# A change to a kernel

A Trainium2 kernel in raw Bass. Each change is traced through the code before it is run; then its result is given, and at the end why.

## The inputs

From the reference program:

~~~python
D_MODEL = 1024
BATCH = 1
SEQ = 512
DEPTH = 2
CHUNK = 64
N_MIXERS = 2
N_A = (DEPTH + 1) // 2
N_B = DEPTH // 2
D_RNN = D_MODEL
RG_BLOCKS = 4
RG_BW = D_RNN // RG_BLOCKS
CONV_W = 4
RG_C = 8.0
SB_HEADS = 16
SB_HEAD_DIM = D_MODEL // SB_HEADS
Q_BLOCK = 128
D_FF = int(math.ceil(8 * D_MODEL / 3 / 256) * 256)
RMS_EPS = 1e-6
DEPTH_2 = 1
GRID_W = 64
HEAD_DIM = 64
NA_HEADS = 8
NA_KH_MAX = 8
NA_KW = 16
NA_QBLK = 16
NA_BAND = 2 * NA_KW
NA_W = NA_HEADS * HEAD_DIM
GQA_HEADS = 8
GQA_KV_HEADS = 2
GQA_QBLK = 128
ROPE_THETA = 10000.0
GQA_Q_W = GQA_HEADS * HEAD_DIM
GQA_KV_W = GQA_KV_HEADS * HEAD_DIM
MEM_TOKENS = 256
MEM_HEADS = 4
MEM_HEAD_DIM = 128
MEM_W = MEM_HEADS * MEM_HEAD_DIM
N_BRANCH = 3
BRANCH_WIDTH = 512
GATE_W = N_BRANCH * D_MODEL
IN_W = 3 * NA_W + GQA_Q_W + 2 * GQA_KV_W + MEM_W + GATE_W
N_EXPERTS = 16
EC_CAPACITY_FACTOR = 2
D_FF_EXPERT = 1024
LN_EPS = 1e-5
DN_ALPHA = (2 * DEPTH_2) ** 0.25
DN_BETA = (8 * DEPTH_2) ** -0.25
NEG_INF = -1e30
def setup_inputs(seed=0):
    out = dict(first_inputs(seed))
    for name, value in second_inputs(seed + 1).items():
        if name != "x":
            out[name + "_2"] = value
    return out
def setup_inputs(seed=0):
    import zlib
    import numpy as np
    out = dict(_drawn_inputs(seed))
    spreads = {}
    factors = {'norm_mix_g': 2.92,
     'a_b_r': 8.0,
     'a_b_i': 8.0,
     'b_gate_2': 8.0,
     'na_rpb_2': 29.273,
     'gqa_q_gain_2': 8.0,
     'gqa_k_gain_2': 8.0,
     'ln2_b_2': 2.75}
    for name, (base, spread) in spreads.items():
        noise = np.random.default_rng([zlib.crc32(name.encode()), seed]).standard_normal(out[name].shape)
        drawn = base * np.exp(spread * noise) if base else spread * noise
        out[name] = __import__('jax').numpy.asarray(drawn.astype(out[name].dtype))
    for name, factor in factors.items():
        out[name] = (out[name] * factor).astype(out[name].dtype)
    return out
~~~

## The kernel

This version passes the check below. Parts that the changes do not touch are left out, as marked.

~~~python
import math
from collections import namedtuple
from contextlib import ExitStack
import numpy as np
import concourse.bass as bass
from concourse import mybir
F = mybir.dt.float32
R = mybir.dt.float32r
B16 = mybir.dt.bfloat16
ALU = mybir.AluOpType
ACT = mybir.ActivationFunctionType
AX = mybir.AxisListType
T = 512
D = 1024
DC = 8
# ... lines 16 to 23 left out
NE = 16
# ... lines 25 to 38 left out
NVEC = _at
# ... lines 40 to 53 left out
    def did(self, *event):
        self.n += self.step
        self.at[event] = self.n
        return self.sem, self.step
# ... lines 58 to 63 left out
class Order:
    def __init__(self):
        self.steps, self.units, self.groups = [], [], {}
        self.bank, self.before = {}, {}
        self.free, self.freed = list(range(8)), {}
    def add(self, *step):
        self.steps.append(step)
    def claim(self, *key):
        b = self.free.pop(0)
        self.bank[key], self.before[key] = b, self.freed.get(b)
    def release(self, key, signal, *event):
        b = self.bank[key]
        assert b not in self.free
        self.freed[b] = (signal, event)
        self.free.append(b)
# ... lines 79 to 99 left out
    def lin_steps(self, key, units, rhs, done, fresh=False, n=T, size=4):
# ... lines 101 to 264 left out
    for half in range(2):
# ... lines 266 to 282 left out
def sb_order(o):
    def project():
        for c in range(DC):
            for i in range(3):
                def done(c=c, i=i):
# ... lines 288 to 297 left out
        for c in range(0, DC, 2):
            def done(c=c):
# ... lines 300 to 338 left out
        o.freed[b] = ("soft", ("t", DC - 1, b // 3))
# ... lines 340 to 352 left out
def mixer2_order(o):
# ... lines 354 to 367 left out
        o.bank[key], o.before[key] = b, obank[b]
# ... lines 369 to 374 left out
    def gate(g, d, size=4):
        def done():
# ... lines 377 to 380 left out
    def branch(g, d, size=4):
        def done():
# ... lines 383 to 390 left out
    def mem_query(h):
        def done():
# ... lines 393 to 457 left out
    def rope(name, tile, size=4):
        def done():
# ... lines 460 to 481 left out
    def values_gq():
        def done():
# ... lines 484 to 533 left out
    def na_pair(c):
        def project():
            for i, name in enumerate(("nq", "nk", "nv")):
                def done(name=name):
# ... lines 538 to 596 left out
        o.freed[b] = obank[b]
# ... lines 598 to 602 left out
    for tb in range(4):
# ... lines 604 to 607 left out
    for k in range(DC):
        us.append(o.unit("w2o", (slice(None), slice(None), k), 8))
        o.add("split", us[k] + AHEAD)
        if k < 5:
            o.add("mix", k, us[k], range(4))
    return us
def experts_order(o, us):
    def block(tb, *between):
        for k in range(5, DC):
            o.add("mix", k, us[k], (tb,))
            for f, a in between:
                if a == k:
                    f()
        for h in range(2):
            o.add("stat", 0, tb, h)
        o.add("norm", 0, tb)
        for h in range(2):
            o.release(("mix", tb, h), *(("lnx", "x", 0, tb), ("ln", "x", 0, tb))[h])
    def turned(tb):
        def run():
            for h in range(2):
                o.claim("xt", tb, h)
            o.add("x_turn", tb)
# ... lines 631 to 661 stand in the diff
    o.add("topk")
    o.release(("aft",), "route", "out", 0)
    o.claim("least")
    o.add("least")
    o.claim("pos")
    o.add("warm", 1, 2)
    o.add("places")
    o.add("warm", 2, 5)
    o.release(("warm",), "ex", "warm", 2)
    o.release(("least",), "route", "chosen")
    o.release(("pos",), "route", "pq")
    def gather(q, d):
        o.claim("ga", q, d)
        o.add("gather", q, d)
        o.release(("ga", q, d), "xs", q, d)
    def scatter(i, *tbs):
        for tb in tbs:
# ... lines 679 to 682 left out
    def back(c):
        if c == 0:
            o.add("ident")
        if c:
            o.claim("xb", c - 1)
            o.add("back_turn", c - 1)
            o.release(("xb", c - 1), "xup", "back", c - 1)
        if c < DC:
            o.claim("xr", c)
            o.add("back", c)
            o.release(("xr", c), "back", c)
    def carry(tb, *halves):
        for h in halves:
            o.claim("fin", tb, h)
            o.add("carry", tb, h)
    for i in range(8):
        q = i // 2
        for n in range(4):
            o.claim("h", i, n)
# ... lines 702 to 716 stand in the diff
            elif i == 7 and k >= 5 and k < 7:
                carry(k - 5, 0, 1)
            elif i == NBACK:
                back(k)
        if i == NBACK:
            back(DC)
# ... lines 723 to 730 left out
        if i % 2 == 0:
            o.claim("gw", q)
# ... lines 733 to 740 left out
        for half in range(2):
# ... lines 742 to 756 left out
        for tb in tbs:
# ... lines 758 to 766 left out
    for tb in range(3):
# ... lines 768 to 792 left out
    for tb in range(4):
# ... lines 794 to 799 left out
    for half in range(2):
# ... lines 801 to 812 left out
def program(nc, I, OUT, plan, stop=None):
    o = whole_order()
    S = {}
    with ExitStack() as ctx:
        def sb(name, shape, dt=F, cx=None):
            return (cx or ctx).enter_context(nc.sbuf_tensor(name, shape, dt))
# ... lines 819 to 821 left out
        PS = ctx.enter_context(nc.psum_tensor("PS", [128, 8, 512], F))
        X = sb("X", [128, DC, T])
        V = sb("V", [128, NVEC])
        C = sb("C", [128, NCST])
        LC = sb("LC", [128, 16])
        WRT = sb("WRT", [128, DC, NE])
# ... lines 828 to 834 stand in the diff
        SQ = sb("SQ", [128, 2, T], F, dense)
        SA = sb("SA", [128, T], F, dense)
        HH = sb("HH", [128, DC, T], R, dense)
        HL = sb("HL", [128, DC, T], R, dense)
        RAW = [sb(f"RAW{i}", [128, 1024], F, dense) for i in range(NRAW)]
        WH = [sb(f"WH{i}", [128, 1024], R, dense) for i in range(NSPL)]
# ... lines 841 to 843 left out
        pa = ExitStack()
        S0 = sb("S0", [128, DC, T], F, pa)
        pa.close()
# ... lines 847 to 854 left out
        pa = ExitStack()
# ... lines 856 to 882 left out
        pa = ExitStack()
# ... lines 884 to 907 left out
        pa.close()
        GH = sb("GH", [128, DC, T], R, ph)
        GL = sb("GL", [128, DC, T], R, ph)
# ... lines 911 to 913 left out
        pa = ExitStack()
        XF = sb("XF", [128, 4, D], F, pa)
        pa.close()
        XL = sb("XL", [128, 4, D], R, px)
        early = [sb(f"SL{i}", [128, 2048], F, px) for i in range(3)]
        XH = sb("XH", [128, 4, D], R, px)
        pa = ExitStack()
        WK = sb("WK", [64, 256], F, pa)
# ... lines 922 to 928 stand in the diff
        TH = sb("TH", [NE, 1], F, pa)
        pa.close()
        XS = sb("XS", [128, DC, 256], F, px)
        PE = sb("PE", [128, 4, 256], R, px)
        HG = [sb("HG", [128, 512], F, px)[:, :], C[:, CST["ones"] + 2048:CST["ones"] + 2560]]
        HT = [t.rearrange("p (c n) -> p c n", n=128) for t in HG]
# ... lines 935 to 938 left out
        x_slots = [X[:, 4 * i:4 * i + 4, :].rearrange("p c t -> p (c t)") for i in range(2)]
        pa = ExitStack()
        once = [sb("SL16", [128, 2048], F, pa)]
        pa.close()
        YOH = sb("YOH", [128, D], R, px)
        YOL = sb("YOL", [128, D], R, px)
        GT = [sb(f"GT{i}", [128, T], R, px) for i in range(2)]
# ... lines 946 to 949 left out
        SD = sb("SD", [128, 3, 4], F, px)
# ... lines 951 to 960 left out
        lin, red, att, tr, ex = (signal(n) for n in ("lin", "red", "att", "tr", "ex"))
        whs, hi, sq, root, gate, soft, prob, turn, silu, yout, xnat, lnx = (signal(n) for n in (
            "whs", "hi", "sq", "root", "gate", "soft", "prob", "turn", "silu", "yout", "xnat", "lnx"))
        wlo, summed, lo, rsv, scaled, conv, xup, turned, stick, smax, masked, gated, roped, route, xs, mul, ln = (
# ... lines 965 to 967 left out
        def vec(n, i=0):
            return V[:, VEC[n] + i:VEC[n] + i + 1]
        def cst(n, a=0, w=128):
            return C[:, CST[n] + a:CST[n] + a + w]
        ident, ones, bones, anti = cst("ident"), cst("ones"), cst("bones"), cst("anti")
# ... lines 973 to 979 left out
        RQ = {f"q{c}": AF[:, 8 * (c % 2):8 * (c % 2) + 8] for c in range(4)}
# ... lines 981 to 983 left out
        def rows(tb, h):
            return X[:, 4 * h:4 * h + 4, 128 * tb:128 * tb + 128]
        def bank(*key):
            return PS[:, o.bank[key], :]
# ... lines 988 to 995 left out
        def freed(*key):
            name, event = o.before[key]
            return S[name](*event)
# ... lines 999 to 1148 left out
        def act_program(e):
            for c in range(DC):
                e.dma_start(X[:, c, :], I["x"][:, c, :]).then_inc(*d_x[c].did())
            for kind, *a in o.steps:
# ... lines 1153 to 1178 left out
                elif kind == "taps":
# ... lines 1180 to 1184 left out
                    e.activation(XC[s][:, :], XB[p][:, 4:T + 4], ACT.Identity, bias=vec("cb", c),
                                 scale=vec("cw", 24 + c)).then_inc(*gate.did("tap", c))
# ... lines 1187 to 1200 left out
                elif kind == "sigmoid":
# ... lines 1202 to 1205 left out
                    e.activation(RI[p][:, w, :], bank("ri", n, p, w), ACT.Sigmoid,
                                 bias=vec(("br", "bi")[w], 2 * n + p)).then_inc(*gate.did("ri", n, p, w))
# ... lines 1208 to 1265 left out
                elif kind == "gate2":
                    g, d = a
                    G = ACC[:, d, :] if g == 2 else GX[:, d % 2, :]
# ... lines 1269 to 1315 left out
                elif kind == "gqa_score":
# ... lines 1317 to 1319 left out
                    for y in range(2):
                        if 4 * c + u >= 2:
                            e.wait_ge(*tr("gt2", *divmod(4 * c + u - 2, 4), y))
                        e.activation(PG[2 * k + y][:, :], bank("gs", c, u, y), ACT.Exp, bias=SM[:, 8 * k + 2 + y:8 * k + 3 + y],
                                     scale=RQ[f"q{c}"][:, 2 * u + y:2 * u + y + 1], accum_out=SM[:, 8 * k + 4 + y:8 * k + 5 + y]).then_inc(
# ... lines 1325 to 1331 left out
                elif kind == "gqa_values":
                    c, u = a
                    if u == 3:
                        e.wait_ge(*att("go", c, 3))
                        e.activation(YP[1][:, 0, c, :], bank("go", c), ACT.Copy).then_inc(*hi.did("b", 4 + c))
# ... lines 1337 to 1350 left out
                elif kind == "na_values":
                    c, u = a
                    if u == 3:
                        e.wait_ge(*att("no", c, 3))
                        e.activation(by_row(YP[0][:, 0, c, :]), by_column(bank("no", c)), ACT.Copy).then_inc(*hi.did("b", c))
                elif kind == "merged":
                    d, = a
                    e.wait_ge(*gated("acc", d))
                    e.activation(GH[:, d, :], ACC[:, d, :], ACT.Copy, scale=0.5).then_inc(*hi.did("g", d))
                elif kind == "stat":
                    n, tb, h = a
                    if h == 0:
                        continue
                    e.wait_ge(*ln("var", n, tb))
                    e.activation(SD[:, 0, tb:tb + 1], MV[:, tb, 1:2], ACT.Sqrt, bias=vec("eps", 1)).then_inc(
                        *lnx.did("sd", n, tb))
# ... lines 1367 to 1389 stand in the diff
                    if i:
                        e.wait_ge(*tr("ht", i - 1, n))
                    if i == NBACK:
                        e.wait_ge(*tr("xb", DC - 2 + n))
                    e.activation(HG[n], bank("h", i, n), ACT.Silu).then_inc(*silu.did(i, n))
                elif kind == "scatter_t":
                    q, j = a
                    if q:
                        e.wait_ge(*ex("sc", 2 * (q - 1) + j, 3, 1))
                    e.wait_ge(*tr("gt", "e", q, j))
                    e.activation(GT[j][:, :], bank("gt", "e", q, j), ACT.Copy).then_inc(*turn.did("gt", q, j))
# ... lines 1401 to 1403 left out
                elif kind == "y_out":
                    i, n = a
                    e.wait_ge(*ex("y", i, n))
                    e.wait_ge(*xs("gw", i // 2))
                    if i:
                        e.wait_ge(*ex("sc", i - 1, 3, 1))
                    e.activation(YOH[:, 512 * n:512 * n + 512], bank("y", i, n), ACT.Copy, scale=GA[:, i:i + 1]).then_inc(
                        *hi.did("y2", i, n))
                elif kind == "ident":
                    e.activation(IR[:, :], ident, ACT.Copy).then_inc(*hi.did("ident"))
                elif kind == "back":
                    c, = a
                    e.wait_ge(*ex("xr", c))
                    e.wait_ge(*(tr("xb", c - 2) if c >= 2 else tr("ht", NBACK - 1, 1)))
                    if c == 0:
                        e.wait_ge(*xs("alpha"))
                    e.activation(HG[c % 2], bank("xr", c), ACT.Identity,
                                 bias=LC[:, 8 + c:9 + c], scale=LC[:, c:c + 1]).then_inc(*back.did(c))
                elif kind == "halves":
                    tb, = a
                    for h in range(2):
                        e.wait_ge(*xup("sc", 6, tb, h))
                        e.activation(XH[:, tb, 512 * h:512 * h + 512].rearrange("p (c t) -> p c t", c=4), rows(tb, h),
                                     ACT.Copy).then_inc(*hi.did("sum", tb, h))
                elif kind == "out" and a[1] % 4 == 0:
                    half, c = a
                    e.wait_ge(*tr("ot", half, c))
                    for y in range(2):
                        e.activation(X[:, c + y, 256 * half:256 * half + 256], bank("ot", half, c)[:, 256 * y:256 * y + 256],
                                     ACT.Identity, bias=vec("l2b", c + y), scale=vec("l2g", c + y)).then_inc(
# ... lines 1434 to 1447 left out
        def dve_scaled(e, dst, src, done, event, m=1.0, r=None):
# ... lines 1449 to 1468 left out
        def dve_program(e):
            for kind, *a in o.steps:
# ... lines 1471 to 1546 left out
                elif kind == "add_x":
                    key, c, m = a
                    e.wait_ge(*lin(*o.last(key)))
                    if m == 1.0:
                        e.tensor_tensor(X[:, c, :], X[:, c, :], bank(*key), ALU.add).then_inc(*xup.did(*key))
# ... lines 1552 to 1554 left out
                elif kind == "swiglu":
# ... lines 1556 to 1559 left out
                    e.wait_ge(*scaled("u", l, i))
# ... lines 1561 to 1563 left out
                elif kind == "sb_consts":
                    e.tensor_copy(IB[:, 0:128], ident).then_inc(*stick.did("ident"))
                    e.tensor_copy(IB[:, 128:256], cst("nmask")).then_inc(*stick.did("consts"))
# ... lines 1567 to 1570 left out
                elif kind == "vn":
                    c, = a
                    e.wait_ge(*tr("vn", c))
                    e.tensor_copy(VN[c % 2][:, :], bank("vn", c)).then_inc(*turned.did("vn", c))
                elif kind == "stick":
                    c, p = a
                    e.wait_ge(*soft("p", c, p))
                    for i in range(4):
                        back = ZP[p][:, OFF[3 - i]:OFF[3 - i] + WID[3 - i]][:, ::-1]
                        e.tensor_tensor_scan(back, ones[:, 0:1].to_broadcast([128, WID[3 - i]]), back, 0.0, ALU.mult,
                                             ALU.add).then_inc(*stick.did("s", c, p, i))
                elif kind == "weigh":
                    c, p = a
                    e.wait_ge(*stick("s", c, p, 3))
                    e.tensor_tensor(ZP[p][:, :], heads_bank(p)[:, 0:1280], ZP[p][:, :], ALU.subtract).then_inc(
                        *stick.did("e", c, p))
                elif kind == "heads":
                    c, = a
                    dve_low(e, OL[:, c, :], bank("val", c), OH[:, c, :], "o", c)
                elif kind == "m2_consts":
                    for n, (a0, w) in enumerate(((0, 512), (512, 256))):
                        e.wait_ge(*red("mask", n))
# ... lines 1593 to 1599 stand in the diff
                        gated.also("mask", n)
                    e.tensor_reduce(SM[:, 0:1], cst("swap"), AX.X, ALU.add).then_inc(*roped.did("sign"))
                    e.wait_ge(*roped("sign"))
                    e.tensor_scalar(cst("sin", 0, 512), cst("sin", 0, 512), SM[:, 0:1], -1.0, ALU.mult, ALU.mult).then_inc(
                        *roped.did("signed"))
                    e.tensor_scalar(HB[:, :], V[:, VEC["bg"]:VEC["bg"] + 24], 0.5, None, ALU.mult).then_inc(*gated.did("hb"))
                    e.tensor_scalar(LC[:, 0:8], V[:, VEC["gfin"]:VEC["gfin"] + 8], ALPHA, None, ALU.mult).then_inc(
                        *gated.did("gfin"))
                elif kind == "final_x":
                    c, = a
                    if c == 0:
                        e.wait_ge(*gated("gfin"))
                    e.scalar_tensor_tensor(out=X[:, c, :], in0=X[:, c, :], scalar=LC[:, c:c + 1], in1=RS[:, :],
# ... lines 1613 to 1621 left out
                elif kind == "mk":
                    h, = a
                    e.wait_ge(*lin(*o.last(("mk", h))))
                    e.tensor_copy(MKV[:, h, 0, :], bank("mk", h)[:, 0:256]).then_inc(*scaled.did("mk", h))
                elif kind == "mv_out":
                    t, = a
                    e.wait_ge(*lin("mv", t))
                    e.tensor_copy(MKV[:, :, 1, 128 * t:128 * t + 128],
                                  bank("mv", t).rearrange("p (h n) -> p h n", h=4)).then_inc(*turned.did("mv", t))
                elif kind == "natural":
                    key, = a
                    e.wait_ge(*tr(*key))
                    if key[0] == "vgn":
                        e.tensor_copy(VG, bank(*key)).then_inc(*turned.did(*key))
                    else:
                        _, c, j = key
                        e.tensor_copy(NV[c % 2][:, 512 * j:512 * j + 512], bank(*key)).then_inc(*turned.did(*key))
                elif kind == "gate2":
                    g, d = a
                    G = ACC[:, d, :] if g == 2 else GX[:, d % 2, :]
# ... lines 1642 to 1646 left out
                elif kind == "branch":
                    g, d = a
                    G = ACC[:, d, :] if g == 2 else GX[:, d % 2, :]
# ... lines 1650 to 1737 left out
                elif kind == "nv":
                    c, = a
                    if c:
                        e.wait_ge(*tr("nvn", c - 1, 1))
# ... lines 1742 to 1768 left out
                elif kind == "stat":
                    n, tb, h = a
                    e.wait_ge(*(ex("sc", 7, tb, h) if n else lin("mix", tb, h)))
                    e.bn_stats(BN[:, tb, h, :], bank(("mix", "fin")[n], tb, h)).then_inc(*ln.did("stat", n, tb, h))
                    if h == 0:
                        continue
                    e.wait_ge(*ln("stat", n, tb, 1))
                    e.bn_aggr(MV[:, tb, :], BN[:, tb, :, :]).then_inc(*ln.did("var", n, tb))
                elif kind == "norm":
                    n, tb = a
                    r = SD[:, 1, tb:tb + 1]
                    e.wait_ge(*lnx("sd", n, tb))
                    e.reciprocal(r, SD[:, 0, tb:tb + 1]).then_inc(*ln.did("rs", n, tb))
                    e.wait_ge(*ln("rs", n, tb))
                    e.tensor_scalar(SD[:, 2, tb:tb + 1], MV[:, tb, 0:1], r, -1.0, ALU.mult, ALU.mult).then_inc(
# ... lines 1784 to 1790 stand in the diff
                    e.wait_ge(*ln("shift", 1, tb))
                    e.tensor_scalar(XF[:, tb, 512:1024], bank("fin", tb, 1), SD[:, 1, tb:tb + 1], SD[:, 2, tb:tb + 1],
# ... lines 1793 to 1819 stand in the diff
                    e.reciprocal(m4, m4).then_inc(*route.did("div"))
                    e.wait_ge(*route("div"))
                    for j in range(2):
                        e.tensor_tensor(AP2[:, :, j, 0:NE], lg[:, 2 * j:2 * j + 2], bc[:, 2 * j:2 * j + 2],
                                        ALU.mult).then_inc(*route.did("padded", j))
                    e.wait_ge(*route("padded", 1))
                    e.tensor_tensor(lg, lg, bc, ALU.mult).then_inc(*route.did("af"))
                elif kind == "topk":
                    e.wait_ge(*tr("aft"))
                    for i in range(CAP // 8):
# ... lines 1830 to 1832 left out
                        best = T8[:, 1 + 8 * i:9 + 8 * i]
                        e.max(best, left).then_inc(*route.did("top", i))
                        e.wait_ge(*route("top", i))
# ... lines 1836 to 1838 left out
                    e.tensor_copy(TB[:, :], T8[32:32 + NE, ::-1]).then_inc(*route.did("back"))
                    e.wait_ge(*route("back"))
                    e.tensor_tensor(TB[:, :], TB[:, :], T8[0:NE, :], ALU.min).then_inc(*route.did("pairs"))
                    e.wait_ge(*route("pairs"))
                    e.tensor_reduce(TH[:, :], TB[:, :], AX.X, ALU.max).then_inc(*route.did("least"))
                elif kind == "upto":
                    e.wait_ge(*wlo("u", nu - 1))
                    e.tensor_tensor(UT[:, 0:128], ident, cst("tri"), ALU.is_ge).then_inc(*gated.did("upto", "tri"))
                    e.tensor_copy(UT[:, 128:256], ones).then_inc(*gated.did("upto"))
                elif kind == "places":
# ... lines 1849 to 1851 left out
                    e.wait_ge(*tr("least"))
                    e.tensor_tensor(ch[:, 0], af, least, ALU.is_gt).then_inc(*route.did("above"))
                    e.tensor_tensor(ch[:, 1], af, least, ALU.is_equal).then_inc(*route.did("chosen"))
                    e.wait_ge(*ex("pos"))
# ... lines 1856 to 1892 left out
                    e.tensor_scalar(LC[:, 8:16], V[:, VEC["l1b"]:VEC["l1b"] + 8], ALPHA, None, ALU.mult).then_inc(
                        *xs.did("alpha"))
# ... lines 1895 to 1927 left out
        def pe_tiles(e, key, k0, k1):
            g, k = o.groups[key], 0
            out = bank(*key)[:, 0:g.n]
            for u, first, nt, ends in g.units:
                wh, wl = WH[u % NSPL], WL[u % NSPL]
                for t in range(nt):
                    if k0 <= k < k1:
# ... lines 1935 to 1938 left out
                        xh, xl = pe_operand(e, g, key, g.k0 + k)
# ... lines 1940 to 1979 left out
        def pe_turn(e, key, parts):
            for j, src in enumerate(parts):
                m = e.transpose(bank(*key)[:, 128 * j:128 * j + 128], src, ident)
                if j == len(parts) - 1:
                    m.then_inc(*tr.did(*key))
        def pe_program(e):
            for kind, *a in o.steps:
# ... lines 1987 to 2004 left out
                elif kind == "gates":
# ... lines 2006 to 2008 left out
                    for p in range(2):
                        for w in range(2):
# ... lines 2011 to 2013 left out
                            for k in range(2):
# ... lines 2015 to 2017 left out
                                ws = slice(128 * m, 128 * m + 128)
# ... lines 2019 to 2021 left out
                            i.then_inc(*lin.did("ri", n, p, w))
                    lin.also("u", u)
                elif kind == "m2_consts":
                    for n, (a0, w) in enumerate(((0, 512), (512, 256))):
                        if o.before[(("mask",), ("mask2",))[n]]:
                            e.wait_ge(*freed(("mask", "mask2")[n]))
# ... lines 2028 to 2035 stand in the diff
                    z = c % 2
                    e.wait_ge(*freed("vn", c))
                    e.wait_ge(*scaled("qkv", c, 2))
                    pe_turn(e, ("vn", c), [QK[z][:, 2, 128 * j:128 * j + 128] for j in range(4)])
                elif kind == "scores":
                    c, before = a
# ... lines 2042 to 2049 left out
                    e.wait_ge(*scaled("qkv", c, 1))
# ... lines 2051 to 2062 left out
                elif kind == "turn_w":
# ... lines 2064 to 2069 left out
                    m.then_inc(*tr.did("w", c, p))
                elif kind == "values":
# ... lines 2072 to 2074 left out
                    e.wait_ge(*turned("vn", c))
# ... lines 2076 to 2193 left out
                elif kind == "na_values":
                    c, u = a
                    if u == 0:
                        e.wait_ge(*freed("no", c))
                        e.wait_ge(*turned("nvn", c, 1))
# ... lines 2199 to 2206 left out
                elif kind == "residual":
                    for tb in range(4):
                        for h in range(2):
                            if o.before["mix", tb, h]:
                                e.wait_ge(*freed("mix", tb, h))
                            for c in range(4):
                                if tb == 0:
                                    e.wait_ge(*xup("final", 4 * h + c))
                                e.matmul(bank("mix", tb, h)[:, 128 * c:128 * c + 128], rows(tb, h)[:, c, :], ident,
                                         start=c == 0, stop=False, is_transpose=True, skip_group_check=True)
                elif kind == "mix":
# ... lines 2218 to 2222 left out
                    for tb in tbs:
                        xh, xl = (G[:, k, 128 * tb:128 * tb + 128] for G in (GH, GL))
                        for h in range(2):
                            out, cols = bank("mix", tb, h), slice(512 * h, 512 * h + 512)
                            e.matmul(out, xh, wh[:, cols], start=False, stop=False, skip_group_check=True)
                            e.matmul(out, xh, wl[:, cols], start=False, stop=False, skip_group_check=True)
                            m = e.matmul(out, xl, wh[:, cols], start=False, stop=k == DC - 1, skip_group_check=True)
                            if k == DC - 1:
                                m.then_inc(*lin.did("mix", tb, h))
                        if k < DC - 1 and tb == 3:
# ... lines 2233 to 2256 stand in the diff
                        e.wait_ge(*freed("warm"))
                        e.wait_ge(*hi("xh", 0))
                    for i in range(n):
                        m = e.matmul(bank("warm"), XH[:, 0, 0:128], XH[:, 0, 0:512], start=True, stop=True)
# ... lines 2261 to 2272 stand in the diff
                    e.wait_ge(*freed("aft"))
                    e.wait_ge(*route("padded", 1))
                    for x in range(2):
                        m = e.transpose(bank("aft")[0:64, 128 * x:128 * x + 128],
                                        AP2[:, x, :, :].rearrange("p j n -> p (j n)"), ident)
                    m.then_inc(*tr.did("aft"))
                elif kind == "least":
                    e.wait_ge(*freed("least"))
                    e.wait_ge(*route("least"))
                    e.transpose(bank("least")[:, 0:NE], TH[:, :].to_broadcast([NE, 128]), ident[0:NE, 0:NE]).then_inc(
                        *tr.did("least"))
                elif kind == "places":
                    e.wait_ge(*freed("pos"))
                    e.wait_ge(*gated("upto"))
# ... lines 2287 to 2289 left out
                    e.matmul(bank("pos")[:, 0:128], UT[:, 0:128], CH[:, :], start=True, stop=False, skip_group_check=True)
                    for j in range(1, 4):
                        e.matmul(pos[:, :, 16 * j:64], UT[:, 128:256], ch[:, :, 0:64 - 16 * j], start=False, stop=False,
                                 skip_group_check=True)
# ... lines 2294 to 2297 left out
                    m.then_inc(*ex.did("pos"))
                elif kind == "gather":
# ... lines 2300 to 2303 left out
                    for tb in range(4):
# ... lines 2305 to 2308 left out
                        cols = slice(128 * d, 128 * d + 128)
                        e.matmul(bank("ga", q, d)[:, 0:256], XH[:, tb, cols], PE[:, tb, :], start=tb == 0, stop=False)
                        m = e.matmul(bank("ga", q, d)[:, 0:256], XL[:, tb, cols], PE[:, tb, :], start=False, stop=tb == 3)
                    m.then_inc(*ex.did("ga", q, d))
                elif kind == "up":
# ... lines 2314 to 2322 left out
                    for n in range(4):
                        for e2 in range(2):
                            x0 = (2 * (i % 2) + e2) * 64
# ... lines 2326 to 2380 left out
                elif kind == "scatter":
# ... lines 2382 to 2390 left out
                    hot, cols = GT[i % 2][:, 128 * tb:128 * tb + 128], slice(512 * h, 512 * h + 512)
# ... lines 2392 to 2394 left out
                elif kind == "back":
# ... lines 2396 to 2399 left out
                    for tb in range(4):
                        out, cols = bank("xr", c)[:, 128 * tb:128 * tb + 128], slice(128 * c, 128 * c + 128)
# ... lines 2402 to 2409 left out
                elif kind == "carry":
                    tb, h = a
                    out, cols = bank("fin", tb, h), slice(512 * h, 512 * h + 512)
# ... lines 2413 to 2450 left out
    half = 32
# ... lines 2452 to 2468 left out
def _layout(a):
    f = {k: np.asarray(v) for k, v in a.items()}
    col = lambda v: np.ascontiguousarray(v.reshape(-1, 128).T)
    vec = np.zeros((128, NVEC), np.float32)
# ... lines 2473 to 2491 left out
    rows = lambda m: np.ascontiguousarray(m.T.reshape(-1, 128, m.shape[0]).transpose(1, 0, 2))
# ... lines 2493 to 2541 left out
~~~

## The check

Each version is built for the chip and then run in the instruction-level simulator with its race detector on. The run must end, and the outputs must be finite and agree with the reference within bounds. A version can fail by a data race, a semaphore race, a deadlock, NaN or inf, wrong values, a read of memory that it has not written, or a refusal by the build. The simulator fills memory that was never written with NaN and refuses most reads of bytes that still belong to an earlier tile.

## Change 1, to the kernel above

~~~diff
--- before.py
+++ after.py
@@ -631,31 +631,29 @@
             o.release(("xt", tb, 0), "xnat", tb)
             o.release(("xt", tb, 1), "route", "xt", tb)
         return run
-    def logits(tb, a=0, b=DC):
-        return lambda: o.add("logits", tb, a, b)
     o.add("upto")
     block(0)
     block(1)
     turned(0)()
     o.claim("lg", 0)
     block(2, (turned(1), 7))
-    block(3, (logits(0), 5), (turned(2), 6))
-    logits(1)()
-    logits(2, 0, 4)()
+    block(3, (turned(2), 6))
+    for tb in range(3):
+        o.add("logits", tb)
     turned(3)()
-    logits(2, 4, DC)()
     o.add("evict_lg", 0, 3)
-    o.release(("lg", 0), "route", "lt", 2)
+    o.release(("lg", 0), "xnat", "lt")
     o.claim("lg", 3)
-    logits(3)()
+    o.add("logits", 3)
     o.add("evict_lg", 3, 4)
-    o.release(("lg", 3), "route", "lt", 3)
+    o.release(("lg", 3), "route", "lt")
     o.claim("lgt")
     o.add("turn_lg", 0, 3)
     o.add("turn_lg", 3, 4)
     o.claim("warm")
     o.add("affinity")
-    o.release(("lgt",), "route", "lg")
+    o.add("xh_last")
+    o.release(("lgt",), "route", "sub")
     o.claim("aft")
     o.add("turn_af")
     o.add("warm", 0, 30)
@@ -702,15 +700,15 @@
         if i == 0:
             o.add("one_hot", 0)
             gather(0, 0)
-            gather(0, 1)
         for k in range(8):
             o.add("up", i, k)
             if i % 2 and i < 7 and k % 2:
                 gather(q + 1, k - 1)
                 gather(q + 1, k)
-            if i == 0 and k % 2 == 0 and k < 6:
-                gather(0, k + 2)
-                gather(0, k + 3)
+            if i == 0 and k % 2 == 0:
+                gather(0, k + 1)
+                if k < 6:
+                    gather(0, k + 2)
             if i == 7 and 1 <= k < 5:
                 scatter(6, k - 1)
                 o.add("halves", k - 1)
@@ -828,7 +826,8 @@
         AF = sb("AF", [128, 4 * NE])
         PO = sb("PO", [128, 4 * NE])
         SM = sb("SM", [128, 16])
-        LB = sb("LB", [128, 16])
+        PICK = sb("PICK", [128, 16])
+        LV = sb("LV", [128, 1])
         dense = ExitStack()
         RS = sb("RS", [128, T], F, dense)
         ST = sb("ST", [128, T], F, dense)
@@ -922,7 +921,7 @@
         UT = sb("UT", [128, 256], R, pa)
         CH = sb("CH", [128, 8 * NE], R, pa)
         PQ = sb("PQ", [128, 8 * NE], F, pa)
-        LT = sb("LT", [NE, T], F, pa)
+        LT = sb("LT", [128, T], F, pa)
         AP2 = sb("AP2", [128, 2, 2, 32], F, pa)
         T8 = sb("T8", [64, CAP + 1], F, pa)
         TB = sb("TB", [NE, CAP + 1], F, pa)
@@ -1367,23 +1366,39 @@
                 elif kind == "norm":
                     n, tb = a
                     e.wait_ge(*ln("shift", n, tb))
-                    e.activation(XF[:, tb, 0:512], bank(("mix", "fin")[n], tb, 0), ACT.Identity,
+                    first = 256 if (n, tb) == (0, 3) else 0
+                    if first:
+                        e.activation(XF[:, tb, 0:first], bank("mix", tb, 0)[:, 0:first], ACT.Identity,
+                                     bias=SD[:, 2, tb:tb + 1], scale=SD[:, 1, tb:tb + 1]).then_inc(*lnx.did("x", n, tb, "half"))
+                    e.activation(XF[:, tb, first:512], bank(("mix", "fin")[n], tb, 0)[:, first:512], ACT.Identity,
                                  bias=SD[:, 2, tb:tb + 1], scale=SD[:, 1, tb:tb + 1]).then_inc(*lnx.did("x", n, tb))
                     if n and tb % 2 == 0:
                         e.activation(XF[:, tb, 512:1024], bank("fin", tb, 1), ACT.Identity, bias=SD[:, 2, tb:tb + 1],
                                      scale=SD[:, 1, tb:tb + 1]).then_inc(*lnx.did("x", 1, tb, 1))
                 elif kind == "x_turn":
                     tb, = a
+                    turned_x = bank("xt", tb, 0).rearrange("p (c t) -> p c t", c=4)
+                    if tb == 3:
+                        e.wait_ge(*tr("xt", 3, "half"))
+                        e.activation(rows(3, 0)[:, 0:2], turned_x[:, 0:2], ACT.Copy).then_inc(*xnat.did(3, "half"))
+                        e.wait_ge(*tr("xt", 3, 0))
+                        e.activation(rows(3, 0)[:, 2:4], turned_x[:, 2:4], ACT.Copy).then_inc(*xnat.did(3))
+                        continue
                     e.wait_ge(*tr("xt", tb, 0))
-                    e.activation(rows(tb, 0), bank("xt", tb, 0).rearrange("p (c t) -> p c t", c=4), ACT.Copy).then_inc(
-                        *xnat.did(tb))
+                    e.activation(rows(tb, 0), turned_x, ACT.Copy).then_inc(*xnat.did(tb))
                     e.wait_ge(*ln("x", 0, tb))
                     if tb == 0:
                         e.wait_ge(*wlo("u", nu - 1))
                     e.activation(XH[:, tb, :], XF[:, tb, :], ACT.Copy).then_inc(*hi.did("xh", tb))
+                elif kind == "evict_lg" and a[0] == 0:
+                    e.wait_ge(*ex("lg", 2))
+                    e.activation(LT[:, 0:384], bank("lg", 0)[:, 0:384], ACT.Identity, bias=LV[:, :]).then_inc(*xnat.did("lt"))
                 elif kind == "affinity":
                     e.wait_ge(*route("sub"))
                     e.activation(AF[:, :], AF[:, :], ACT.Exp).then_inc(*prob.did("route"))
+                elif kind == "xh_last":
+                    e.wait_ge(*ln("x", 0, 3))
+                    e.activation(XH[:, 3, :], XF[:, 3, :], ACT.Copy).then_inc(*hi.did("xh", 3))
                 elif kind == "silu":
                     i, n = a
                     e.wait_ge(*ex("h", i))
@@ -1593,7 +1608,15 @@
                         e.tensor_copy(cst("mask", a0, w), bank(("mask", "mask2")[n])[:, 0:w]).then_inc(
                             *gated.did("mask", n, "copy"))
                         if n == 1:
-                            e.tensor_copy(LB[:, :], bank("mask2")[:, 256:272]).then_inc(*gated.did("lb"))
+                            e.memset(LV[:, :], 0.0).then_inc(*gated.did("lv"))
+                            e.wait_ge(*gated("lv"))
+                            e.tensor_copy(LV[0:NE, :], bank("mask2")[0:NE, 256:257]).then_inc(*gated.did("lb"))
+                            for g in range(1, 4):
+                                if g > 1:
+                                    e.wait_ge(*gated("pick", g - 1))
+                                b = 32 * g + 16 * (g % 2)
+                                e.tensor_tensor(PICK[:, :], PICK[:, :] if g > 1 else cst("ident", 0, 16),
+                                                cst("ident", b, 16), ALU.add).then_inc(*gated.did("pick", g))
                             e.tensor_tensor(WRT[:, :, :], WRT[:, :, :],
                                             V[:, VEC["l1g"]:VEC["l1g"] + DC].unsqueeze(2).to_broadcast([128, DC, NE]),
                                             ALU.mult).then_inc(*scaled.did("router"))
@@ -1784,7 +1807,11 @@
                         *ln.did("shift", n, tb))
                     if n == 0:
                         e.wait_ge(*ln("shift", 0, tb))
-                        e.tensor_scalar(XF[:, tb, 512:1024], bank("mix", tb, 1), r, SD[:, 2, tb:tb + 1],
+                        first = 256 if tb == 3 else 0
+                        if first:
+                            e.tensor_scalar(XF[:, tb, 512:512 + first], bank("mix", tb, 1)[:, 0:first], r, SD[:, 2, tb:tb + 1],
+                                            ALU.mult, ALU.add).then_inc(*ln.did("x", 0, tb, "half"))
+                        e.tensor_scalar(XF[:, tb, 512 + first:1024], bank("mix", tb, 1)[:, first:512], r, SD[:, 2, tb:tb + 1],
                                         ALU.mult, ALU.add).then_inc(*ln.did("x", 0, tb))
                 elif kind == "norm_right":
                     tb, = a
@@ -1793,27 +1820,29 @@
                                     ALU.mult, ALU.add).then_inc(*ln.did("x", 1, tb))
                 elif kind == "x_turn":
                     tb, = a
-                    e.wait_ge(*tr("xt", tb, 1))
-                    e.tensor_copy(rows(tb, 1), bank("xt", tb, 1).rearrange("p (c t) -> p c t", c=4)).then_inc(
-                        *route.did("xt", tb))
-                elif kind == "evict_lg":
-                    t0, t1 = a
-                    e.wait_ge(*ex("lg", t1 - 1))
-                    cols = slice(128 * t0, 128 * t1)
-                    e.tensor_copy(LT[:, cols], bank("lg", t0)[0:NE, cols]).then_inc(*route.did("lt", t1 - 1))
-                    if t0 == 0:
+                    turned_x = bank("xt", tb, 1).rearrange("p (c t) -> p c t", c=4)
+                    if tb == 3:
+                        e.wait_ge(*tr("xt", 3, "half"))
+                        e.tensor_copy(rows(3, 1)[:, 0:2], turned_x[:, 0:2]).then_inc(*route.did("xt", 3, "half"))
+                        e.wait_ge(*tr("xt", 3, 1))
+                        e.tensor_copy(rows(3, 1)[:, 2:4], turned_x[:, 2:4]).then_inc(*route.did("xt", 3))
                         e.memset(AP2[:, :, :, :], 0.0).then_inc(*route.did("pad"))
                         e.memset(T8[:, 0:1], 4.0).then_inc(*route.did("top"))
+                        continue
+                    e.wait_ge(*tr("xt", tb, 1))
+                    e.tensor_copy(rows(tb, 1), turned_x).then_inc(*route.did("xt", tb))
+                elif kind == "evict_lg" and a[0] == 3:
+                    e.wait_ge(*ex("lg", 3))
+                    e.tensor_scalar(LT[:, 384:512], bank("lg", 3)[:, 384:512], LV[:, :], None, ALU.add).then_inc(
+                        *route.did("lt"))
                 elif kind == "affinity":
                     lg = AF[:, :].rearrange("p (a e) -> p a e", a=4)
                     m4, bc = SM[:, 0:4], SM[:, 0:4].unsqueeze(2).to_broadcast([128, 4, 16])
+                    given = bank("lgt")[:, 0:64].rearrange("p (a e) -> p a e", a=4)
                     e.wait_ge(*ex("lgt"))
-                    e.tensor_tensor(lg, bank("lgt")[:, 0:64].rearrange("p (a e) -> p a e", a=4),
-                                    LB[:, :].unsqueeze(1).to_broadcast([128, 4, 16]), ALU.add).then_inc(*route.did("lg"))
-                    e.wait_ge(*route("lg"))
-                    e.tensor_reduce(m4, lg, AX.X, ALU.max).then_inc(*route.did("max"))
+                    e.tensor_reduce(m4, given, AX.X, ALU.max).then_inc(*route.did("max"))
                     e.wait_ge(*route("max"))
-                    e.tensor_tensor(lg, lg, bc, ALU.subtract).then_inc(*route.did("sub"))
+                    e.tensor_tensor(lg, given, bc, ALU.subtract).then_inc(*route.did("sub"))
                     e.wait_ge(*prob("route"))
                     e.tensor_reduce(m4, lg, AX.X, ALU.add).then_inc(*route.did("sum"))
                     e.wait_ge(*route("sum"))
@@ -2028,8 +2057,8 @@
                         m = e.matmul(bank(("mask", "mask2")[n])[:, 0:w], anti, cst("mask", a0, w), start=True, stop=True)
                         if n == 1:
                             for c in range(DC):
-                                m = e.matmul(bank("mask2")[:, 256:272], vec("l1b", c).to_broadcast([128, 128]),
-                                             WRT[:, c, :], start=c == 0, stop=c == DC - 1, skip_group_check=True)
+                                m = e.matmul(bank("mask2")[0:NE, 256:257], WRT[:, c, :], vec("l1b", c),
+                                             start=c == 0, stop=c == DC - 1, skip_group_check=True)
                         m.then_inc(*red.did("mask", n))
                 elif kind == "vn":
                     c, = a
@@ -2233,24 +2262,42 @@
                             m.then_inc(*lin.did("u", u))
                 elif kind == "x_turn":
                     tb, = a
+                    if tb == 3:
+                        e.wait_ge(*freed("xt", 3, 0))
+                        e.wait_ge(*freed("xt", 3, 1))
+                        e.wait_ge(*lnx("x", 0, 3, "half"))
+                        e.wait_ge(*ln("x", 0, 3, "half"))
+                        for c in (0, 1, 4, 5):
+                            m = e.transpose(bank("xt", 3, c // 4)[:, 128 * (c % 4):128 * (c % 4) + 128],
+                                            XF[:, 3, 128 * c:128 * c + 128], ident)
+                        m.then_inc(*tr.did("xt", 3, "half"))
+                        for h in range(2):
+                            e.wait_ge(*(ln if h else lnx)("x", 0, 3))
+                            for c in (4 * h + 2, 4 * h + 3):
+                                m = e.transpose(bank("xt", 3, h)[:, 128 * (c % 4):128 * (c % 4) + 128],
+                                                XF[:, 3, 128 * c:128 * c + 128], ident)
+                            m.then_inc(*tr.did("xt", 3, h))
+                        continue
                     for h in range(2):
                         e.wait_ge(*freed("xt", tb, h))
                         e.wait_ge(*(ln if h else lnx)("x", 0, tb))
                         pe_turn(e, ("xt", tb, h), [XF[:, tb, 512 * h + 128 * c:512 * h + 128 * c + 128] for c in range(4)])
                 elif kind == "logits":
-                    tb, c0, c1 = a
+                    tb, = a
                     if tb % 3 == 0:
                         e.wait_ge(*freed("lg", tb))
-                    e.wait_ge(*scaled("router"))
-                    for c in range(c0, c1):
-                        if c == 0:
-                            e.wait_ge(*xnat(tb))
-                        elif c == 4:
-                            e.wait_ge(*route("xt", tb))
-                        m = e.matmul(bank("lg", tb // 3 * 3)[0:NE, 128 * tb:128 * tb + 128], WRT[:, c, :], X[:, c, 128 * tb:128 * tb + 128],
-                                     start=c == 0, stop=c == DC - 1, skip_group_check=True)
-                    if c1 == DC:
-                        m.then_inc(*ex.did("lg", tb))
+                    if tb == 0:
+                        e.wait_ge(*scaled("router"))
+                    for r in range(2):
+                        part = (tb, "half") if (tb, r) == (3, 0) else (tb,)
+                        e.wait_ge(*xnat(*part))
+                        e.wait_ge(*route("xt", *part))
+                        for c in (2 * r, 2 * r + 1, 2 * r + 4, 2 * r + 5):
+                            g = 2 * (c // 4) + c % 2
+                            m = e.matmul(bank("lg", tb // 3 * 3)[32 * g:32 * g + 32, 128 * tb:128 * tb + 128],
+                                         WRT[:, c - c % 2:c - c % 2 + 2, :].rearrange("p c n -> p (c n)"),
+                                         X[:, c, 128 * tb:128 * tb + 128], start=r == 0, stop=r == 1, skip_group_check=True)
+                    m.then_inc(*ex.did("lg", tb))
                 elif kind == "warm":
                     w, n = a
                     if w == 0:
@@ -2261,12 +2308,13 @@
                     m.then_inc(*ex.did("warm", w))
                 elif kind == "turn_lg":
                     t0, t1 = a
-                    e.wait_ge(*route("lt", t1 - 1))
+                    e.wait_ge(*(xnat if t0 == 0 else route)("lt"))
                     if t0 == 0:
                         e.wait_ge(*freed("lgt"))
+                        e.wait_ge(*gated("pick", 3))
                     for tb in range(t0, t1):
-                        m = e.transpose(bank("lgt")[:, 16 * tb:16 * tb + 16], LT[:, 128 * tb:128 * tb + 128],
-                                        ident[0:NE, 0:NE])
+                        m = e.matmul(bank("lgt")[:, 16 * tb:16 * tb + 16], LT[:, 128 * tb:128 * tb + 128], PICK[:, :],
+                                     start=True, stop=True, skip_group_check=True)
                     if t1 == 4:
                         m.then_inc(*ex.did("lgt"))
                 elif kind == "turn_af":
~~~

### Trace

1. The hunks, in order.
- Order, block and logits: `logits` becomes one step per `tb`. Release of `lg 0` moves to `xnat "lt"`, `lg 3` to `route "lt"`, `lgt` to `route "sub"`. A step `xh_last` is added.
- Order, gathers for q=0 are re-spaced over k.
- `LB` [128,16] becomes `PICK` [128,16] plus `LV` [128,1].
- `LT` goes from [16,512] to [128,512].
- ACT: `norm` (0,3) and `x_turn` 3 are split in halves. `evict_lg` 0 moves to ACT, and `xh_last` takes XH[:,3].
- DVE `m2_consts`: LV and PICK are built.
- DVE: `norm` 3 and `x_turn` 3 are halved, the AP2 and T8 memsets move, `evict_lg` 3 adds LV, and `affinity` reads `lgt` in PSUM.
- PE `m2_consts`: the bias product becomes a [16,1] column.
- PE: `x_turn` 3 is split, `logits` writes four quadrants, `turn_lg` becomes matmuls with PICK.

2. Gathers. Before the k loop comes d=0. k=0 adds 1 and 2, k=2 adds 3 and 4, k=4 adds 5 and 6, k=6 adds 7. `up` k=1 follows gather 1, k=3 follows 3, k=5 follows 5, k=7 follows 7. All eight come once, each before its use.

3. Are the new logits arithmetically right? r=0 takes c=0,1,4,5 with g=0,1,2,3; r=1 takes c=2,3,6,7 with g=0,1,2,3. The stationary operand is the pair `WRT[:, c - c % 2:c - c % 2 + 2, :]`, 32 columns, so the output is 32 partitions from 32g. Even c leaves its good product in the first 16 rows, odd c in the last 16. Good rows are 0-15, 48-63, 64-79 and 112-127. PICK adds ident columns at `b = 32 * g + 16 * (g % 2)`: g=1 gives 48, g=2 gives 64, g=3 gives 112. These agree. `start=r == 0` clears bits only for the bank and quadrant written, as the Trainium skill's PSUM page states, and r=1 adds in that same quadrant. Earlier `tb` columns are finished, so clearing their bits does no harm. All 128 partitions of LT get finite data, so zero rows of PICK stay harmless.

4. Bias. PE writes `bank("mask2")[0:NE, 256:257]` from `WRT[:, c, :]` and `vec("l1b", c)`, giving [16,1]. DVE waits on `red("mask", n)` before copying, and scales WRT only later in its queue. `memset(LV)` is followed by `wait_ge(*gated("lv"))`, then the copy to partitions 0-15. Rows 16-127 stay 0, so PICK sums the bias exactly once. PICK's in-place adds wait on `gated("pick", g - 1)`, and PE waits on `gated("pick", 3)`. `gated.also("mask", 1)` now records a later count, which is only stricter.

5. Affinity. `tensor_reduce(m4, given, ...)` and `tensor_tensor(lg, given, bc, ...)` each have one PSUM tensor input, which is legal for VectorE. `route("max")` lies between them. `lgt` is released at `sub`, after both reads. ACT's Exp waits on `route("sub")`. No fault there.

6. `xh_last` follows `affinity` on ACT, which waits on `route("sub")`. Could DVE be held on `hi("xh", 3)` before producing `sub`? The printed DVE lines from `x_turn` 3 through `affinity` hold no such wait. XF[:,3,0:512] was written by ACT itself, but ACT has since waited on `tr("xt", 3, 0)`, which PE signals after `lnx("x", 0, 3)`, so it has landed. The XL lines are left out.

7. Release counts: `lnx` and `ln` "x" events for tb=3 stand after "half" on the same counter, so the releases of mix 3 cover both halves. `tr`, `xnat` and `route` counts run half first, then full, matching their queues.

8. `x_turn` 3 across the engines. PE does
`for c in (0, 1, 4, 5): m = e.transpose(bank("xt", 3, c // 4)...`
then `m.then_inc(*tr.did("xt", 3, "half"))`. Thus bank xt(3,0) has columns 0-255 and bank xt(3,1) columns 0-255. Next, for h=0, PE waits `lnx("x", 0, 3)` and transposes c=2 and 3 into columns 256-511 of the same bank xt(3,0). For h=1 it waits `ln("x", 0, 3)` and writes columns 256-511 of xt(3,1).
ACT does `wait_ge(*tr("xt", 3, "half"))` and reads `turned_x[:, 0:2]`, which is columns 0-255 of xt(3,0), signalling `xnat.did(3, "half")`. DVE does the like on xt(3,1), signalling `route.did("xt", 3, "half")`.

9. Does anything keep PE's second pair behind ACT's first read? PE's waits in that branch are `freed` of the two banks, the two "half" events, `lnx("x", 0, 3)` and `ln("x", 0, 3)`. Neither `xnat(3, "half")` nor `route("xt", 3, "half")` is awaited until `logits` 3, after all eight transposes. Conversely ACT's first read waits only on the half count, not on `tr("xt", 3, 0)`. The pair is unordered in both directions.

10. Are disjoint columns enough? The skill's PSUM page says a TensorE write and a ScalarE or VectorE read of one bank and quadrant at the same time collide even at disjoint columns, with no arbitration and wrong reads. Each transpose covers all 128 partitions, so all four quadrants are shared; 512 fp32 columns are exactly one 2 KiB bank.

11. Does timing separate them? On ACT the order is norm first half, norm second half, then the half read. The second norm's completion is also what frees PE for c=2 and 3. So both begin around the same event: ACT's 256-column read of xt(3,0) and PE's writes to xt(3,0). The same holds for DVE with xt(3,1), where PE additionally waits `ln("x", 0, 3)`. Overlap is the expected schedule.

12. Remaining places. `evict_lg` 0 on ACT reads bank `lg 0` while PE's next logits go to `lg 3`, a separately claimed bank. LT columns 0-383 and 384-511 have different writers, awaited through `xnat("lt")` and `route("lt")`. The AP2 memset precedes the padded writes on DVE, with `route("div")` between. Space grows by LV's few bytes.

13. Weighing: logits, bias, PICK, affinity and gathers close. The one fault is the half read of banks xt(3,0) and xt(3,1) while PE writes the other half of the same bank, with no semaphore between. It comes early in the router phase, before any value could be judged. The forecast is a data race in the form of a PSUM bank conflict; the doubt left is whether the detector works by bank or by bytes.

Verdict before the run: it fails with a data race (chance of passing: 12 in 100).

### Result

The version failed with a data race.

~~~text
PsumBankConflict: PSUM bank conflict (core 0): DVE READ(PS) and the earlier PE WRITE(PS) both use PSUM bank 2, partitions 0-31, and nothing orders them: the earlier instruction is PE instruction #7405 and engine DVE is only synchronized with PE instructions through #7401.
Prior Instruction I-15194 :  PE Matmult out=[dt.float32@PS_set+1408:[[4096, 128], [1, 128]]] in=[dt.float32@C_set:[[2752, 128], [1, 128]], dt.float32@XF_set+3968:[[4096, 128], [1, 128]]] start_tensor_calc=True stop_tensor_calc=True is_transpose=True tile_size=(128, 128) tile_position=(0, 0)  update:S[s_tr]++1
Current Instruction I-6138 : DVE TensorCopy wait:S[s_tr]>=104 out=[dt.float32@X_set+2432:[[4096, 128], [512, 2], [1, 128]]] in=[dt.float32@PS_set+1024:[[4096, 128], [1, 256]]]  update:S[s_route]++1
  Fi
~~~

## Trying a fix

Steps 8 to 11 found this. #7405 is PE's `c=7` transpose (XF+3968, PS+1408); `S[s_tr]>=104` is DVE's half wait, covering PE through #7401, `c=5`. PE must await each half read; ACT's bank has the same gap. The message is cut after "Fi".

~~~diff
--- before.py
+++ after.py
@@ -2274,4 +2274,5 @@
                         for h in range(2):
                             e.wait_ge(*(ln if h else lnx)("x", 0, 3))
+                            e.wait_ge(*(route("xt", 3, "half") if h else xnat(3, "half")))
                             for c in (4 * h + 2, 4 * h + 3):
                                 m = e.transpose(bank("xt", 3, h)[:, 128 * (c % 4):128 * (c % 4) + 128],
~~~

PE now writes columns 256-511 of each bank only after that bank's half read has completed, and the second read still waits for `tr("xt", 3, h)`. No cycle arises: each half read needs only `tr("xt", 3, "half")`, signalled before the new waits. No count or space changes. What remains is a fault in the later router steps that the first stop hid, such as the reuse of LT's bytes or the left-out XL lines. Chance of passing: 85 in 100.

The patched version passed the check.

The run confirms that the two added waits close the conflict and that no further fault stops the check; the patched version was not run on a chip. It is a cure. The forecast's "each half read needs only" is too narrow: each also stands behind both norm halves in its own engine's queue, which still makes no cycle. It gives up the overlap of PE's second-pair transposes with the half read of the same bank; PE's `c=2` and `c=3` transposes may still overlap DVE's half read of the other bank. Neither wait was tested alone.

## Why change 1 failed

The rule comes from the message and the Trainium skill's PSUM page: two engines may not use one bank and quadrant unordered, even at disjoint columns.

The former `x_turn` waited on `tr("xt", tb, 0)` on ACT and `tr("xt", tb, 1)` on DVE, each sent after all four transposes of that bank; this protected the copies.

On a chip an overlap raises `PSUM_COLLISION` and mostly spoils the read; the actual overlap was not run.

The trace in hindsight. Steps 8 to 10 decided it. The message names the DVE pair; the ACT pair on `xt(3,0)` has the same shape but was not reported.

Recounted from step 3: good rows 0-15, 48-63, 64-79, 112-127 and PICK offsets 48, 64, 112 hold.

Step 11's "Overlap is the expected schedule" is a guess at timing, and so is its "both begin around the same event": the logits of tb 0 to 2 stand before `x_turn` 3 in PE's queue, so the second norm may already be done. Step 12's "separately claimed bank" follows from the printed order: `turned(3)` has put two banks on the free list ahead of `lg 0`, and `claim` takes the front one; `freed("lg", 3)` guards reuse. Step 6 left the XL lines open; the patched version passed with them as they are.

The result settles step 13's doubt: the detector objects by bank, at disjoint columns.

To carry over. When one semaphore signal for a whole PSUM bank is split so that a reader starts on finished columns, check whether TensorE still writes other columns of that bank, in a quadrant that is read, without waiting for the reader; the split needs separate banks, separate quadrants or a wait.
